# A change to a kernel

A Trainium2 kernel in Tile. Each change is traced through the code before it is run; then its result is given, and at the end why.

## The inputs

From the reference program:

~~~python
D_MODEL = 1024
BATCH = 1
SEQ = 512
DEPTH = 2
GRID_W = 64
CTX_LEN = 256
N_MIXERS = 3
Q_BLOCK = 128
ROPE_THETA = 10000.0
NORM_EPS = 1e-6
N_MOD = 6
MLA_HEADS = 8
MLA_Q_LORA = 512
MLA_KV_LORA = 256
MLA_NOPE = 128
MLA_ROPE = 64
MLA_V = 128
CONV_WIDTH = 3
CONV_DIM = D_MODEL
GQA_HEADS = 16
GQA_KV_HEADS = 8
GQA_HEAD_DIM = 128
MOE_GROUPS = 4
MOE_EXPERTS_PER_GROUP = 8
MOE_EXPERTS = MOE_GROUPS * MOE_EXPERTS_PER_GROUP
MOE_TOP_K = 2
MOE_FF = 512
MOE_BLOCK = 128
kernel_name = "hybrid_mla_conv_gqa_hier_moe_dit"
~~~

The reference program's inputs, by name, type and shape:

~~~text
x: float32 [1, 512, 1024]
c: float32 [1, 1024]
ctx: float32 [1, 256, 1024]
c_ctx: float32 [1024]
w_mod: float32 [2, 1024, 6144]
b_mod: float32 [2, 6144]
norm_mix_g: float32 [2, 1024]
norm_ffn_g: float32 [2, 1024]
mla_w_dq: float32 [1, 1024, 512]
mla_g_q: float32 [1, 512]
mla_w_uq: float32 [1, 512, 1536]
mla_w_dkv: float32 [1, 1024, 320]
mla_g_kv: float32 [1, 256]
mla_w_ukv: float32 [1, 256, 2048]
mla_w_o: float32 [1, 1024, 1024]
conv_w_in: float32 [1, 1024, 3072]
conv_w: float32 [1, 3, 1024]
conv_w_out: float32 [1, 1024, 1024]
gqa_w_qkv: float32 [0, 1024, 4096]
gqa_q_norm_g: float32 [0, 128]
gqa_k_norm_g: float32 [0, 128]
gqa_w_o: float32 [0, 2048, 1024]
moe_w_group: float32 [2, 1024, 4]
moe_b_group: float32 [2, 4]
moe_w_expert: float32 [2, 1024, 32]
moe_b_expert: float32 [2, 32]
moe_w_gate: float32 [2, 32, 1024, 512]
moe_w_up: float32 [2, 32, 1024, 512]
moe_w_down: float32 [2, 32, 512, 1024]
final_norm_g: float32 [1024]
~~~

## The kernel

This version passes the check below. Parts that the changes do not touch are left out, as marked.

~~~python
from contextlib import ExitStack
import numpy as np
import concourse.bass as bass
import concourse.tile as tile
from concourse import mybir
from concourse._compat import with_exitstack
F32 = mybir.dt.float32
F32R = mybir.dt.float32r
BF16 = mybir.dt.bfloat16
I32 = mybir.dt.int32
U32 = mybir.dt.uint32
AF = mybir.ActivationFunctionType
ALU = mybir.AluOpType
AX = mybir.AxisListType.X
PSUM = bass.MemoryType.PSUM
P = 128
D = 1024
SEQ = 512
CTX = 256
NKEY = CTX + SEQ
DEPTH = 2
# ... lines 22 to 27 left out
EXPERTS = 32
FURTHER = 4
LISTS = EXPERTS + FURTHER
GROUPS = 4
PER = 8
FF = 512
SLOTS = 64
# ... lines 35 to 37 left out
NTAB = 5
C_ID = 0
# ... lines 40 to 52 left out
def _constants():
    pos = np.arange(SEQ)
    half = ROPE // 4
    inv = np.float32(THETA) ** (-np.arange(half, dtype=np.float32) / np.float32(half))
    ang = np.stack([(pos // GRID_W), (pos % GRID_W)]).astype(np.float32)[:, :, None] * inv
# ... lines 58 to 77 left out
def backbone(ctx: ExitStack, tc: tile.TileContext, A, out):
    nc = tc.nc
    sync, act, dve, pool, pe = nc.sync, nc.scalar, nc.vector, nc.gpsimd, nc.tensor
    keep = ctx.enter_context(tc.tile_pool(name="keep", bufs=1))
# ... lines 82 to 85 left out
    def wblk(name, dt=F32):
        return ws.tile([P, TILE], dt, tag="w", name=name)
    def ozblk(name, dt=F32R):
        return oz.tile([P, TILE], dt, tag="oz", name=name)
# ... lines 90 to 128 left out
    ident = kc[:, C_ID:C_ID + P]
# ... lines 130 to 136 left out
    mcol = keep.tile([P, DEPTH, 6, 2, 8], F32, name="mcol")
    R = keep.tile([P, 4, EXPERTS, NTAB], BF16, name="R")
    posm = keep.tile([P, 4, EXPERTS], F32, name="posm")
    cnt = keep.tile([P, EXPERTS], F32, name="cnt")
# ... lines 141 to 149 left out
    def mod_finish(psum, macc, l, g):
        nr = 2 if (l, g) == (0, 0) else 1
        tps = psum.tile([P, 4, P], F32, tag="s1", name=f"mtp{l}{g}")
        for q in range(4):
            pe.transpose(tps[:, q, :], macc[:, :, q], ident)
        tv = tps.rearrange("p q (v h s) -> p v h q s", v=2, h=2)
        for r in range(nr):
            dve.tensor_add(
                mcol[:, l, 2 * g:2 * g + 2, r, :].rearrange("p v (h q) -> p v h q", h=2),
# ... lines 159 to 162 left out
    def mod_gain(l, v, nr):
        if v in (1, 4):
            for r in range(nr):
                c = mcol[:, l, v, r, :]
                dve.scalar_tensor_tensor(c, c, 1.0, gcol[l][:, 0 if v == 1 else 1, :], op0=ALU.add, op1=ALU.mult)
    def mod_steps(psum, wacc, l, v, h, blk, by_pool):
# ... lines 169 to 173 left out
        def step(j):
            w, c = mv[j // 4][:, j % 4], lat[:, j:j + 1]
            if j == 0:
                act.activation(wacc, w, AF.Identity, scale=c)
            elif by_pool:
                if j % 2:
                    dve.tensor_scalar_mul(w, w, c)
                else:
                    act.activation(w, w, AF.Identity, scale=c)
# ... lines 183 to 185 left out
        def finish():
            ps = psum.tile([P, 8], F32, tag="s1", name=f"mps{l}{v}{h}")
# ... lines 188 to 191 left out
            dve.tensor_add(mcol[hs, l, v, 0, :], ps[hs], bcol[l][hs, v, :])
# ... lines 193 to 195 left out
    def diag_rows(diag, col, engine=dve):
        engine.tensor_mul(diag.rearrange("k (p j) -> k p j", j=8),
                       ident.unsqueeze(2).to_broadcast([P, P, 8]),
                       col.unsqueeze(1).to_broadcast([P, P, 8]))
    def rstd_of(sp, ss, n, dim, name, within=None):
        if within is None:
            v, s, r, t = (sp.tile([P, n], F32, tag=f"r{k}{n}", bufs=4 if k == "r" else 2, name=name + k) for k in "vsrt")
        else:
            v, s, r, t = (within[:, k * n:(k + 1) * n] for k in range(4))
# ... lines 205 to 214 left out
    def norms(srcs, junk):
# ... lines 216 to 218 left out
        def root(i):
            v = rstd_of(None, nrm[:, 10 * i:10 * i + 2], 2, D, "", nrm[:, 10 * i + 2:])
            r.extend(v[:, k:k + 1] for k in range(2))
# ... lines 222 to 227 left out
    def keep_clock(psum, tag, n, name, after=None):
        ps = psum.tile([P, 512], F32, tag=tag, name=f"idle{name}")
# ... lines 230 to 233 left out
    def transposed(tp, src):
        v = src.rearrange("t (p j) -> t j p", j=8)
        for j in range(8):
            pe.transpose(tp[j // 4][:, j % 4, :], v[:, j, :], ident)
    STEPS = SEQ // SLOTS
    gates, downs, whose = {}, {}, {}
    def of_expert(w, l, e):
        if e < EXPERTS:
            return A[w][l, e]
        return A[w][l, bass.ds(whose[l, e], 1)].rearrange("o k f -> (o k) f")
    def gate_block(l, e, i, b):
        gates[l, e, i] = b.rearrange("p (j f) -> p j f", j=4)
        h = i // 2
        sync.dma_start(gates[l, e, i], of_expert(("moe_w_gate", "moe_w_up")[i % 2], l, e).rearrange(
            "(p j) f -> p j f", j=8)[:, 4 * h:4 * h + 4, :])
    def load_gates(l, n, big):
        if n < 4 * LISTS:
            gate_block(l, n // 4, n % 4, (ozblk if n % 13 in (2, 3) else big)(f"gu{l}_{n}", F32))
    def load_down(l, e, blk=wblk):
        if e < EXPERTS + FURTHER or blk is not wblk:
            downs[l, e] = []
            for h in range(2):
                b = blk(f"d{l}_{e}_{h}").rearrange("p (q f) -> p q f", q=2)
                sync.dma_start(b, of_expert("moe_w_down", l, e)[256 * h:256 * h + 256].rearrange("(q p) f -> p q f", q=2))
                downs[l, e].append(b)
    def wo_half(w, nm, dh, rawblk, blk):
        wv = w.rearrange("(k p) f -> p k f", p=P)
        raws, hi, lo, steps = [], [], [], []
        def load():
            for kh in range(2):
# ... lines 264 to 266 left out
                raws.append(raw)
        def make(kh, k):
            if k == 0:
                hi.append(blk(f"woh{nm}{dh}{kh}", F32R))
                lo.append(blk(f"wol{nm}{dh}{kh}", F32R))
            s = slice(k * 512, (k + 1) * 512)
            split(hi[kh][:, s], lo[kh][:, s], raws[kh][:, s], pool if k % 2 else dve)
        for kh in range(2):
            for k in range(4):
                steps.append(lambda kh=kh, k=k: make(kh, k))
        return load, steps, hi, lo
    def out_projection(psum, sp, l, hi, lo, halves, x, big, within, per_tile, begun):
        g1b = big(f"g1{l}")
        g1, diag = g1b[:, :D], g1b[:, D:]
        diag_rows(diag, mcol[:, l, 2, 0, :])
        n, pending = 0, []
        for dh in range(2):
            wh, wl = halves[dh]
            for t in range(4):
                ps, done = begun.get(n) or (psum.tile([P, 512], F32, tag="s1", name=f"op{l}{dh}{t}"), [])
                for k in range(len(done), 8):
# ... lines 288 to 290 left out
                    within(dh, t, k)
                if n == len(begun) // 2:
                    for h in range(2):
                        gps = psum.tile([P, 512], F32, tag="s1", name=f"g1ps{l}{h}")
                        pe.matmul(gps, ones, diag[:, h * 512:(h + 1) * 512], start=True, stop=True)
                        act.copy(g1[:, h * 512:(h + 1) * 512], gps)
                    diag_rows(diag, mcol[:, l, 5, 0, :], pool)
                if n == 3:
                    gps = psum.tile([P, 512], F32, tag="s1", name=f"g2ps{l}")
# ... lines 300 to 303 left out
                pending.append((ps, t))
# ... lines 305 to 313 left out
    def router_parts(psum, sp, l, x, big):
        NL = GROUPS + EXPERTS
# ... lines 316 to 318 left out
        bias = sp.tile([P, NL], F32, tag="bge", name=f"bge{l}")
        sync.dma_start(bias[:, :GROUPS], A["moe_b_group"][l].partition_broadcast(P))
        sync.dma_start(bias[:, GROUPS:], A["moe_b_expert"][l].partition_broadcast(P))
# ... lines 322 to 327 left out
        tb = big(f"rtmp{l}")
        dve.memset(tb[:, :1], 0.0)
        normed = dram.tile([SEQ, D], F32, name=f"normed{l}")
        def weights():
            ps = psum.tile([P, NL], F32, tag="s1", name=f"shp{l}")
            for j in range(8):
                pe.matmul(ps[:NL, 0:1], wr[:, j, :], mcol[:, l, 3, 0, j:j + 1], start=j == 0, stop=j == 7)
            dg = sp.tile([P, NL], F32, tag="shd", name=f"shd{l}")
            act.copy(dg[:NL, 0:1], ps[:NL, 0:1])
            dve.tensor_scalar_mul(dg[:NL], ident[:NL, :NL], dg[:NL, 0:1])
            for j in range(8):
                dve.tensor_scalar_mul(wr[:, j, :], wr[:, j, :], mcol[:, l, 4, 0, j:j + 1])
            hold["dg"] = dg
        def shifts():
            dg = hold["dg"]
            ps = psum.tile([P, NL], F32, tag="s1", name=f"shb{l}")
            pe.matmul(ps, ones[:NL, :], dg[:NL], start=True, stop=True)
            act.copy(shr, ps)
        def square(t):
            if t == 0:
                xn = [big(f"xn{l}{i}").rearrange("p (b f) -> p b f", b=2) for i in range(2)]
# ... lines 349 to 356 left out
        def turn(t):
            hold[t] = [psum.tile([P, 4, P], F32, tag="s1", name=f"ftp{l}{t}{h}") for h in range(2)]
# ... lines 359 to 363 left out
        def logits(t):
            fT = hold["fT"]
            ps = psum.tile([P, P], F32, tag="s1", name=f"lgp{l}{t}")
# ... lines 367 to 370 left out
        def logits_turn(t):
            lT = hold["lT", t]
            pt = hold["pt", t] = psum.tile([P, NL], F32, tag="s1", name=f"lgt{l}{t}")
            pe.transpose(pt, lT[:NL], ident[:NL, :NL])
        def logits_out(t):
            dve.scalar_tensor_tensor(lg[:, t, :], hold["pt", t], hold["r", t], shr, op0=ALU.mult, op1=ALU.add)
        def exp_tables():
            act.activation(nrm[:, 31:], ones[:, :1], AF.Exp)
        def route():
# ... lines 380 to 410 left out
            keep_clock(psum, "s1", 18, f"a{l}")
# ... lines 412 to 420 left out
            bt = bias.unsqueeze(1).to_broadcast([P, 4, NL])
# ... lines 422 to 431 left out
            keep_clock(psum, "s1", 12, f"q{l}", q.rearrange("p a b -> p (a b)"))
# ... lines 433 to 443 left out
            asg = sp.tile([P, 4, EXPERTS], BF16, tag="asg", name=f"asg{l}")
            ghe = gh.unsqueeze(3).to_broadcast([P, 4, GROUPS, PER])
            dve.tensor_mul(asg.rearrange("p t (g e) -> p t g e", g=GROUPS), deep(q), ghe)
            pp = psum.tile([P, 4, EXPERTS], F32, tag="s1", name=f"pp{l}")
# ... lines 448 to 450 left out
            cp = psum.tile([P, EXPERTS], F32, tag="s1", name=f"cp{l}")
            for u in range(4):
                pe.matmul(cp, ones_b, asg[:, u, :], start=u == 0, stop=u == 3)
            keep_clock(psum, "s1", 10, f"b{l}")
# ... lines 455 to 459 left out
            p1 = new(4, EXPERTS)
# ... lines 461 to 463 left out
            def rest():
# ... lines 465 to 473 left out
                left = q.rearrange("p (t g) e -> p t (g e)", g=GROUPS)
                for n in range(3):
                    dve.tensor_copy(R[:, :, :, 2 + n], left)
                    if n < 2:
                        dve.tensor_sub(left, left, R[:, :, :, 2 + n])
# ... lines 479 to 481 left out
    def moe(l, x, big, normed, weights, gain, start, step, ahead=lambda i: None):
        with ExitStack() as st:
            psum = st.enter_context(tc.tile_pool(name=f"mps{l}", bufs=1, space=PSUM))
            mp = st.enter_context(tc.tile_pool(name=f"mp{l}", bufs=1))
            tA, tB = ozblk(f"mA{l}", F32), ozblk(f"mB{l}", F32)
# ... lines 487 to 491 left out
            xTo = tB[:, 1024:1536].rearrange("p (j s) -> p j s", s=SLOTS)
            ys = tB[:, 1536:2048]
            tab = mp.tile([P, LISTS + 1, 2], F32, name=f"tab{l}")
            rows = mp.tile([P, LISTS // 2 + 1], U32, name=f"rows{l}")
            xgs = big(f"xg{l}").rearrange("p (b f) -> p b f", b=2)
            xgs = [xgs[:, i] for i in range(2)]
            NB = 2
            def onehot(pos, first, nb, tag):
                pt = mp.tile([P, 4, nb, SLOTS], BF16, tag=f"pt{nb}", bufs=nb, name=f"pt{l}_{tag}")
                dve.tensor_tensor(pt, pos.unsqueeze(3).to_broadcast([P, 4, nb, SLOTS]),
                                  iota[:, first:first + SLOTS].unsqueeze(1).unsqueeze(1).to_broadcast([P, 4, nb, SLOTS]),
                                  op=ALU.is_equal)
                return pt
            def table(pt, r, nb, c0, tag, cols=range(NTAB), bank=("xt", 1)):
                tb = psum.tile([P, nb, NTAB], F32, tag=bank[0], bufs=bank[1], name=f"tb{l}_{tag}")
                ks = slice(cols[0], cols[-1] + 1)
                for i in range(nb):
                    for t in range(4):
                        for h in range(2):
                            pe.matmul(tb[64 * h:64 * h + 64, i, ks], pt[:, t, i], r[:, t, i, ks],
                                      start=t == 0, stop=t == 3, tile_position=(0, 64 * h))
                cc = slice(c0, c0 + nb)
                if 0 in cols:
                    dve.tensor_reduce(tab[:, cc, 0], tb[:, :, 0:2], axis=AX, op=ALU.add)
                    dve.tensor_scalar_add(tab[:, cc, 0], tab[:, cc, 0], 4096.0)
                if NTAB - 1 in cols:
                    dve.tensor_reduce(tab[:, cc, 1], tb[:, :, 2:5], axis=AX, op=ALU.add)
            def gather(c, firsts, dst):
                for h in range(2):
                    hs = slice(64 * h, 64 * h + 64)
                    dve.tensor_scalar_min(rows[hs, c:c + 1], tab[hs, firsts[h], 0:1], SEQ - 1.0)
                pool.indirect_dma_start(dst, None, normed[:], bass.IndirectOffsetOnAxis(ap=rows[:, c:c + 1], axis=0))
            def fetch(b, js, bank):
                xt = psum.tile([P, len(js), P], F32, tag=bank, name=f"xt{l}_{b}_{js[0]}")
                v = xgs[b % 2].rearrange("s (p j) -> s j p", j=8)
                for j in js:
                    pe.transpose(xt[:, j - js[0], :], v[:, j, :], ident)
                def out_(engine=act):
                    for j in js:
                        if engine is act:
                            act.activation(xTs[b % 2][:, j], xt[:, j - js[0], :], AF.Identity,
                                           bias=mcol[:, l, 3, 0, j:j + 1], scale=mcol[:, l, 4, 0, j:j + 1])
                        else:
                            dve.tensor_scalar(xTs[b % 2][:, j], xt[:, j - js[0], :], mcol[:, l, 4, 0, j:j + 1],
                                              mcol[:, l, 3, 0, j:j + 1], op0=ALU.mult, op1=ALU.add)
                return out_
            def gate_up(xT, e, gu, between):
                for j in range(8):
                    for s in range(2):
                        pe.matmul(gu[64 * s:64 * s + 64, :], xT[:, j, :], gates[l, e, j // 4 * 2 + s][:, j % 4, :],
                                  start=j == 0, stop=j == 7, tile_position=(0, 64 * s))
                    if j in between:
                        between[j]()
                for i in range(2):
                    cs = slice(i * 256, (i + 1) * 256)
                    act.activation(ys[:64, cs], gu[:64, cs], AF.Silu)
                    dve.tensor_mul(ys[:64, cs], ys[:64, cs], gu[64:, cs])
            def h_T(tag, beside=lambda: None):
                tp = psum.tile([P, 256], F32, tag="ht", name=f"htp{l}_{tag}")
                for i in range(2):
                    for q in (2 * i, 2 * i + 1):
                        pe.transpose(tp[:, q * 64:(q + 1) * 64], ys[:64, q * P:(q + 1) * P], ident[:64, :64])
                    act.copy(hT[:, 128 * i:128 * i + 128], tp[:, 128 * i:128 * i + 128])
                    if i == 0:
                        beside()
            def down(e, y):
                d = downs[l, e]
                for k in range(4):
                    for h in range(2):
                        pe.matmul(y[64 * h:64 * h + 64, :], hT[:, k * 64:(k + 1) * 64], d[k // 2][:, k % 2, 512 * h:512 * h + 512],
                                  start=k == 0, stop=k == 3, tile_position=(0, 64 * h))
            def weighted(y, tw, lo_engine=pool):
                dve.scalar_tensor_tensor(ys, y, tw[:, 1:2], g2, op0=ALU.mult, op1=ALU.mult)
                y0, y1 = yst[:, 0], yst[:, 1]
                act.copy(y0[:64], ys[:64])
                act.copy(y1[64:], ys[64:])
                dve.tensor_scalar(ohs, iota, tw[:, 0:1], None, op0=ALU.is_equal)
                lo_engine.tensor_sub(y0[64:], ys[:64], y0[:64].bitcast(F32))
                dve.tensor_sub(y1[:64], ys[64:], y1[64:].bitcast(F32))
            def combine(ns, tag):
                for n in ns:
                    t, h = n // 2, n % 2
                    cps = psum.tile([P, 512], F32, tag="c", bufs=3, name=f"c{l}_{tag}_{n}")
                    pe.matmul(cps, ohs[:, t * P:(t + 1) * P], yst[:, h], start=True, stop=True)
                    xs = x[t][:, 512 * h:512 * h + 512]
                    dve.tensor_add(xs, xs, cps)
            sc = tB[:, 256:512]
            cur = mp.tile([P, 8], F32, name=f"cur{l}")
            rc = mp.tile([P, 4, 1, NTAB], BF16, name=f"rc{l}")
            posx = mp.tile([P, 4, FURTHER], F32, name=f"posx{l}")
            Rx = mp.tile([P, 4, FURTHER, NTAB], BF16, name=f"Rx{l}")
            owner = mp.tile([1, FURTHER + 1], I32, name=f"owner{l}")
            nov, first = sc[:, :EXPERTS], sc[:, 128:128 + EXPERTS]
            wide_ = tB[:, 1024:1536]
            def count_further():
                th = wide_[:, 256:256 + STEPS]
                cmp = wide_[:, :EXPERTS * STEPS].rearrange("p (e s) -> p e s", s=STEPS)
                a, b = sc[:, 32:80], sc[:, 80:128]
                def counted():
                    dve.tensor_scalar(th, iota[:, :STEPS], float(SLOTS), float(SLOTS), op0=ALU.mult, op1=ALU.add)
                    dve.tensor_tensor(cmp, cnt.unsqueeze(2).to_broadcast([P, EXPERTS, STEPS]),
                                      th.unsqueeze(1).to_broadcast([P, EXPERTS, STEPS]), op=ALU.is_gt)
                    dve.memset(sc[:, 32:128], 0.0)
                    dve.tensor_reduce(nov, cmp, axis=AX, op=ALU.add)
                def placed():
                    u, v = a, b
                    dve.tensor_copy(u[:, 16:], nov)
                    for d in (1, 2, 4, 8, 16):
                        dve.tensor_add(v[:, 16:], u[:, 16:], u[:, 16 - d:48 - d])
                        u, v = v, u
                    dve.tensor_sub(first, u[:, 16:], nov)
                    dve.tensor_copy(novi, u[:1, 47:48])
                    dve.tensor_copy(Rx[:, :, :, :2], R[:, :, :FURTHER, :2])
                return [counted, placed]
            def select(ks, n, pos, r, own):
                d = sc[:, 160:160 + n * EXPERTS].rearrange("p (k e) -> p k e", e=EXPERTS)
                m = wide_[:, 256:256 + n * EXPERTS].rearrange("p (k e) -> p k e", e=EXPERTS)
                f = sc[:, 224:224 + n]
                g = sc[:, 228:228 + n]
                g4 = sc[:, 160:160 + 4 * n].rearrange("p (t k) -> p t k", t=4)
                prod = wide_[:, :4 * n * EXPERTS].rearrange("p (t k e) -> p t k e", t=4, e=EXPERTS)
                full = [P, n, EXPERTS]
                def which():
                    dve.tensor_tensor(d, ks.unsqueeze(2).to_broadcast(full), first.unsqueeze(1).to_broadcast(full), op=ALU.subtract)
                    dve.tensor_tensor(m, d, nov.unsqueeze(1).to_broadcast(full), op=ALU.is_lt)
                    dve.scalar_tensor_tensor(m, d, 0.0, m, op0=ALU.is_ge, op1=ALU.mult)
                    dve.tensor_mul(d, d, m)
                    dve.tensor_reduce(f, d, axis=AX, op=ALU.add)
                    dve.tensor_scalar(f, f, float(SLOTS), SLOTS + 1.0, op0=ALU.mult, op1=ALU.add)
                    dve.tensor_mul(d, m, iota[:, :EXPERTS].unsqueeze(1).to_broadcast(full))
                    dve.tensor_reduce(g, d, axis=AX, op=ALU.add)
                    dve.tensor_copy(own, g[:1])
                def places():
                    for t in range(4):
                        dve.scalar_tensor_tensor(prod[:, t], posm[:, t, :].unsqueeze(1).to_broadcast(full), 1.0, m,
                                                 op0=ALU.add, op1=ALU.mult)
                    dve.tensor_reduce(pos, prod, axis=AX, op=ALU.add)
                    for t in range(4):
                        dve.tensor_sub(pos[:, t], pos[:, t], f)
                def part(c):
                    for t in range(4):
                        dve.tensor_mul(prod[:, t], R[:, t, :, c].unsqueeze(1).to_broadcast(full), m)
# ... lines 634 to 673 stand in the diff
                pos, r = of[:, :, at:at + NB], rs_of[:, :, at:at + NB, :]
                pts[b] = onehot(pos, 0, NB, f"b{b}")
                def rest(cols=range(NTAB)):
                    table(pts[b], r, NB, b * NB, f"b{b}c{cols[0]}", cols)
                    if 0 in cols:
                        gather(b, (b * NB, b * NB + 1), xgs[b % 2])
                return rest
            act.copy(g2, gain)
            for n in range(9, 11):
                load_gates(l, n, big)
            rest = [tables(b) for b in range(2)]
            rest[0](range(2))
            keep_clock(psum, "gu", 12, f"e{l}")
            weights()
            for n in range(11, 13):
                load_gates(l, n, big)
            for h in range(2):
                fetch(0, range(4 * h, 4 * h + 4), ("o", "xt")[h])((act, dve)[h])
            rest[0](range(2, NTAB))
            rest[1]()
# ... lines 694 to 700 stand in the diff
                gate_up(xTs[b % 2][:, :, SLOTS * i:SLOTS * i + SLOTS], e, gu, between)
# ... lines 702 to 708 stand in the diff
                evac()
                if e > 1 and few:
                    few.pop(0)()
                down(e, y)
            few = count_further()
# ... lines 714 to 719 stand in the diff
                after = tables(b + 2) if e % 2 == 0 and b + 2 < LISTS // NB else lambda: None
                expert(e, y)
                weighted(y, tab[:, e], dve if e == LISTS - 1 else pool)
                after()
                if e == EXPERTS - 6:
# ... lines 725 to 733 stand in the diff
                    for t in range(4):
                        combine((2 * t, 2 * t + 1), e)
                        if l == 0:
                            keep_clock(psum, "o", 2, f"c{l}{t}")
                        if t:
                            step(t - 1)
                    step(3)
                    if l == 0:
                        keep_clock(psum, "o", 8, f"d{l}")
                for n in range(4 * e + 13, 4 * e + 17):
                    load_gates(l, n, big)
                if e + 3 < LISTS - 1:
# ... lines 746 to 753 stand in the diff
    class _PS:
        def __init__(self, singles, doubles=None):
            self.singles, self.doubles, self.n = list(singles), doubles, 0
        def tile(self, shape, dt, tag, name):
            if tag == "s2":
                return self.doubles.tile(shape, dt, tag=tag, name=name, bufs=1)
            at = self.n % sum(b for _, b in self.singles)
            self.n += 1
            for p, bufs in self.singles:
                if at < bufs:
                    return p.tile(shape, dt, tag=tag, name=name, bufs=bufs)
                at -= bufs
    st_ps, st_s2 = ExitStack(), ExitStack()
    singles = st_ps.enter_context(tc.tile_pool(name="ps0", bufs=1, space=PSUM))
    ps0 = _PS([(singles, 6)], st_s2.enter_context(tc.tile_pool(name="ps0d", bufs=1, space=PSUM)))
    ckT = [kv.tile([P, 2, NKEY], F32R, name=f"ckT{i}") for i in range(2)]
    kA = kv.tile([P, NKEY], F32R, name="kA")
    kB = kv.tile([P, NKEY], F32R, name="kB")
    kq = kv.tile([P, C_ALL - C_START], F32, name="kq")
    rq = kv.tile([P, 2, 4], F32, name="rq")
    cqT = [xblk(f"cqT{i}", F32R).rearrange("p (j t) -> p j t", j=4) for i in range(2)]
    raws, uq, ukv = {}, {}, {}
    def load_pair(hp):
        a, b = wblk(f"wu{hp}")[:, :8 * QW], wblk(f"wk{hp}")[:, :1024]
        sync.dma_start(a.rearrange("p (j f) -> p j f", j=4),
                       A["mla_w_uq"][0].rearrange("(j p) f -> p j f", p=P)[:, :, hp * 2 * QW:(hp + 1) * 2 * QW])
        sync.dma_start(b.rearrange("p (j f) -> p j f", j=2),
                       A["mla_w_ukv"][0].rearrange("(j p) f -> p j f", p=P)[:, :, hp * 512:(hp + 1) * 512])
        raws[hp] = (a, b)
    def split_q(hp):
        a = raws[hp][0]
        uH, uL = wblk(f"uH{hp}", F32R)[:, :8 * QW], wblk(f"uL{hp}", F32R)[:, :8 * QW]
        av = a.rearrange("p (j h c) -> p j h c", j=4, h=2)
        uH, uL = (x.rearrange("p (j g c) -> p j g c", j=4, g=3) for x in (uH, uL))
        for j in range(4):
            split(uH[:, j, 2, :].rearrange("p (h c) -> p h c", h=2), uL[:, j, 2, :].rearrange("p (h c) -> p h c", h=2),
                  av[:, j, :, NOPE:], dve)
            split(uH[:, j, 0:2, :], uL[:, j, 0:2, :], av[:, j, :, :NOPE], pool)
        uq[hp] = (uH, uL)
    def split_kv(hp):
        b = raws[hp][1]
        kvS = wblk(f"kvS{hp}", F32R)
        for j in range(2):
            s = slice(j * 512, (j + 1) * 512)
            split(kvS[:, s], kvS[:, 1024 + j * 512:1024 + (j + 1) * 512], b[:, s], pool if hp else dve)
        ukv[hp] = kvS.rearrange("p (w j h s c) -> p w j h s c", w=2, j=2, h=2, s=2)
    with st_c:
        sp = cp_
        cx = wblk("cx").rearrange("p (t d) -> p t d", t=2)
        for t in range(2):
            sync.dma_start(cx[:, t], A["ctx"][0, t * P:(t + 1) * P])
        mv = [mod_load(0, 0, j, wblk) for j in range(2)]
        gq = sp.tile([P, 4], F32, name="gq")
        with nc.allow_non_contiguous_dma(reason="512 gains, 3 x 1024 taps"):
            sync.dma_start(gq, A["mla_g_q"][0].rearrange("(m p) -> p m", p=P))
            sync.dma_start(cw, A["conv_w"][0].rearrange("w (m p) -> p w m", p=P))
        for l in range(DEPTH):
            load_columns(l, kv, sync)
        mv += [mod_load(0, 0, j, ozblk if j > 4 else wblk) for j in range(2, 8)]
        wdkv, wdq = [], []
        for h in range(2):
            raw = wblk(f"wdkv{h}")[:, :4 * KW].rearrange("p (j f) -> p j f", j=4)
            sync.dma_start(raw, A["mla_w_dkv"][0].rearrange("(p j) f -> p j f", j=8)[:, 4 * h:4 * h + 4, :])
            wdkv.append(raw)
        for h in range(2):
            raw = wblk(f"wdq{h}").rearrange("p (j f) -> p j f", j=4)
            sync.dma_start(raw, A["mla_w_dq"][0].rearrange("(p j) f -> p j f", j=8)[:, 4 * h:4 * h + 4, :])
            wdq.append(raw)
# ... lines 822 to 831 left out
        dve.tensor_copy(R[:, :, :, 0], kc[:, C_PIDX:C_PIDX + 1].unsqueeze(1).to_broadcast([P, 4, EXPERTS]))
        dve.tensor_copy(R[:, :, :, 1], kc[:, C_TIDX:C_TIDX + 4].unsqueeze(2).to_broadcast([P, 4, EXPERTS]))
        xsrc = x0 + [cx[:, 0], cx[:, 1]]
        xss, xr, xtp = [], [], []
        def x_square(i):
            xss.append(sp.tile([P, 1], F32, tag="xss", bufs=4, name=f"xss{i}"))
            sq_sum(xss[i], xsrc[i], D, junk)
        def x_root(i):
            xr.append(rstd_of(sp, xss[i], 1, D, f"xr{i}"))
        def x_turn(i):
            v = xsrc[i].rearrange("t (p j) -> t j p", j=8)
            xtp.append([ps0.tile([P, 4, P], F32, tag="s1", name=f"xtp{i}{h}") for h in range(2)])
            for j in range(8):
                pe.transpose(xtp[i][j // 4][:, j % 4, :], v[:, j, :], ident)
# ... lines 846 to 873 left out
        aHl = [ozblk(f"aHl{i}").rearrange("p (j t) -> p j t", j=4) for i in range(2)]
        aLl = [ozblk(f"aLl{i}").rearrange("p (j t) -> p j t", j=4) for i in range(2)]
        aHc = eblk("aHc").rearrange("p (j t) -> p j t", j=8)
        aLc = eblk("aLc").rearrange("p (j t) -> p j t", j=8)
        wkS = [wblk(f"wkS{n}", F32R)[:, :6 * KW].rearrange("p (w j f) -> p w j f", w=2, j=3) for n in range(3)]
        wqS = []
        def mod_x(raw, r, j):
            dve.tensor_scalar(raw, raw, mcol[:, 0, 1, r, j:j + 1], mcol[:, 0, 0, r, j:j + 1], op0=ALU.mult, op1=ALU.add)
        def split_wk(j):
            split(wkS[j // 3][:, 0, j % 3], wkS[j // 3][:, 1, j % 3], wdkv[j // 4][:, j % 4], pool)
        def split_wq(j):
            if j % 2 == 0:
                wqS.append(eblk(f"wqS{j // 2}").rearrange("p (w j f) -> p w j f", w=2, j=2))
# ... lines 887 to 925 left out
        def ckv_T(t):
            tp = ps0.tile([P, 2, 2 * P], F32, tag="s1", name=f"cktp{t}")
            for i in range(2):
                for j in range(2):
                    pe.transpose(tp[:, j, i * P:(i + 1) * P], ckn[t + i][:, j * P:(j + 1) * P], ident)
# ... lines 931 to 953 left out
        def cq_evac(m):
            act.activation(cqT[0][:, m, :], cq[m], AF.Identity, scale=gq[:, m:m + 1])
# ... lines 956 to 993 left out
        for t in range(6):
            pe.transpose(kps[:, t * P:(t + 1) * P], kpe[:, t].rearrange("t c i -> t (c i)"), ident)
# ... lines 996 to 1004 left out
        for i in range(2):
            dve.tensor_scalar(rq[:, i], r, scale * (1 - 2 * i), 0.0, op0=ALU.mult, op1=ALU.add)
    with tc.tile_pool(name="att", bufs=1) as sp:
# ... lines 1008 to 1017 left out
        def late(copy, rest):
            if copy is not None:
                lates[0].append(copy)
            lates[1].append(rest)
# ... lines 1022 to 1062 left out
        def values(hp, n):
# ... lines 1064 to 1067 left out
            ps = ps0.tile([P, 2, 2, P], F32, tag="s1", name=f"v{hp}_{n}")
# ... lines 1069 to 1113 left out
        def soft(u, s, m):
            p = sp.tile([P, NKEY], F32, tag="p", bufs=2, name=f"p{u}")
            sm = small[:, 2 + u % 2:3 + u % 2]
            act.activation(p, s[:, :NKEY], AF.Exp, bias=m, scale=rq[:, 0, u % 4:u % 4 + 1], accum_out=sm)
# ... lines 1118 to 1123 left out
        def prob_T(u):
# ... lines 1125 to 1129 left out
            for k3 in range(2):
                tp = ps0.tile([P, 3, P], F32, tag="s1", name=f"ptp{u}{k3}")
                for k in range(3):
                    pe.transpose(tp[:, k, :], p[:, (3 * k3 + k) * P:(3 * k3 + k + 1) * P], ident)
                t = pT[u // 2][k3]
                out_.append((t[:, 0, :, qq], t[:, 1, :, qq], tp))
            return out_
        avs = {}
        def attend(f, part):
# ... lines 1139 to 1147 left out
            if h % 2 == 0 and f % 2 == 0:
                oT[h // 2] = ozblk(f"oT{h // 2}").rearrange("p (w h t) -> p w h t", w=2, h=2)
# ... lines 1150 to 1161 left out
        for hp in range(4):
            u = 8 * hp
            side[u].append(lambda hp=hp: values(hp, 1))
            side[u].append(lambda hp=hp: values(hp, 2))
            side[u + 1].append(lambda h=2 * hp + 1: q_nope(h))
            side[u + 2].append(lambda h=2 * hp + 1: keys(h))
            if hp < 3:
                side[u].insert(0, lambda hp=hp: load_pair(hp + 1))
                side[u + 2].append(lambda hp=hp: split_q(hp + 1))
                side[u + 3].append(lambda hp=hp: rope_a(hp + 1))
                side[u + 3].append(lambda hp=hp: split_kv(hp + 1))
                side[u + 4].append(lambda hp=hp: q_nope(2 * hp + 2))
                side[u + 5].append(lambda hp=hp: rope_b(hp + 1))
                side[u + 5].append(lambda hp=hp: keys(2 * hp + 2))
                side[u + 6].append(lambda hp=hp: rope_c(hp + 1))
                side[u + 6].append(lambda hp=hp: values(hp + 1, 0))
        WO_AT = {27: (0, 1, 2), 28: (3, 4, 5), 29: (6, 7)}
        EARLY = {28: ((0, (0, 1)),), 29: ((0, (2, 3)),), 30: ((0, (4, 5)),), 31: ((1, (0, 1, 2)),), 32: ((1, (3, 4, 5)),)}
        def early(t, ks_):
# ... lines 1181 to 1183 left out
            for k in ks_:
# ... lines 1185 to 1187 left out
                done.append(k)
        waccs = (wacc, iota)
        def mod_blk(i):
            return lambda name: (ozblk(name, F32) if i < 7 or name[-1] == "0" and i < 11 else
                                 wblk(name) if i < 11 else xblk(name))
        halves = [mod_steps(ps0, waccs[i % 2], *lv, i % 2, mod_blk(i), True)
                  for i, lv in enumerate((l, v) for l, v in [(0, v) for v in range(2, 6)] + [(1, v) for v in range(2)]
                                         for _ in range(2))]
        for n in range(96):
            u = 1 + n * 30 // 96
            if n % 4 == 0:
                side[max(u - 2, 0)].append(lambda n=n: halves[n // 8][0](n % 8 // 4))
            mods[u].append(lambda n=n: halves[n // 8][1](n % 8))
# ... lines 1201 to 1207 left out
        for u in range(32 + 1):
# ... lines 1209 to 1228 left out
            if u == 25:
                wo[0] = wo_half(A["mla_w_o"][0], 0, 0, wblk, wblk)
                wo[0][0]()
            if u == 30:
                wo[1] = wo_half(A["mla_w_o"][0], 0, 1, wblk, lambda name, dt: big(name, dt))
# ... lines 1234 to 1245 left out
    ps0 = _PS([(singles, 6), (st_ps.enter_context(tc.tile_pool(name="psb", bufs=1, space=PSUM)), 2)])
    sync.dma_start(iota, A["consts"][:, C_IOTA:C_IOTA + SEQ])
    bigp = ctx.enter_context(tc.tile_pool(name="big", bufs=12))
    def big(name, dt=F32):
        return bigp.tile([P, TILE * 4 // mybir.dt.size(dt)], dt, tag="blk", name=name)
    def finish_mixer(psum, sp, l, hi, lo, w, first_half, x, second=None, begun={}):
        if second is None:
            second = wo_half(w, l, 1, wblk, big)
            second[0]()
        _, steps1, h1, l1 = second
        (square, root, scaled, turn, turned, logits, logits_turn, logits_out, route, normed, weights,
         shifts, exp_tables) = router_parts(psum, sp, l, x, big)
        work = list(steps1)
        def within(dh, t, k):
# ... lines 1260 to 1269 left out
        def per_tile(dh, t):
            if dh == 0:
                for f in work[2 * t:2 * t + 2]:
                    f()
                if t == 1:
                    for n in range(2):
                        load_gates(l, n, big)
# ... lines 1277 to 1280 left out
                if t == 3:
                    load_down(l, 0)
                    load_down(l, 1)
                    load_down(l, 2)
# ... lines 1285 to 1298 left out
        gain = out_projection(psum, sp, l, hi, lo, ((first_half[2], first_half[3]), (h1, l1)), x, big, within, per_tile, begun)
        for n in range(2, 8):
            load_gates(l, n, big)
        rest = route()
        load_gates(l, 8, big)
        return normed, rest, gain
    with tc.tile_pool(name="sm0", bufs=1) as sp:
# ... lines 1306 to 1310 left out
    def load_in(mq, s):
        for h in range(2):
            raw = wblk(f"wi{mq}{s}{h}")
# ... lines 1314 to 1316 left out
    def split_in(mm, s, first=dve):
        w = big(f"wis{mm}{s}", F32R).rearrange("p (w j c) -> p w j c", w=2, j=8)
# ... lines 1319 to 1322 left out
    def ahead(i):
        load_in(0, (1, 2, 0)[i])
        if i == 2:
            split_in(0, 1, pool)
    junk = big("junk1").rearrange("p (b f) -> p b f", b=2)
    ry, start, step, last = norms(x1, lambda i: junk[:, i % 2])
    moe(0, x1, big, normed, rest, gain, start, step, ahead)
    with tc.tile_pool(name="ps1", bufs=1, space=PSUM) as psum_:
        ps1 = _PS([(psum_, 8)])
        with tc.tile_pool(name="sm1", bufs=1) as sp:
            load_columns(1, sp, sync)
            aH = [big(f"a1H{i}", F32R).rearrange("p (j t) -> p j t", j=4) for i in range(2)]
            aL = [big(f"a1L{i}", F32R).rearrange("p (j t) -> p j t", j=4) for i in range(2)]
            xT1 = [big(f"x1T{i}").rearrange("p (j t) -> p j t", j=4) for i in range(2)]
            tps, nd = {}, {}
            def scaling(i):
                nd[i] = sp.tile([P, P], F32, tag="nd", bufs=4, name=f"nd{i}")
                dve.tensor_scalar_mul(nd[i], ident, ry[i])
# ... lines 1341 to 1346 left out
            def turned(q):
                ts = slice(2 * q * P, (2 * q + 2) * P)
                for k in range(4):
                    for j in (2 * k, 2 * k + 1):
                        o, sc, sh = xT1[j // 4][:, j % 4, ts], mcol[:, 1, 1, 0, j:j + 1], mcol[:, 1, 0, 0, j:j + 1]
                        if k % 2 == 0:
                            act.activation(o, tps[q][k][:, j % 2, :], AF.Identity, bias=sh, scale=sc)
# ... lines 1354 to 1372 left out
            def load_half(i):
                halves[i] = mod_steps(ps1, wacc, 1, 2 + i // 2, i % 2, big, False)
# ... lines 1375 to 1377 left out
            for mm in range(8):
# ... lines 1379 to 1382 left out
                if mm % 2 == 0:
                    zT[mm // 2] = ozblk(f"zT{mm // 2}").rearrange("p (w h t) -> p w h t", w=2, h=2)
# ... lines 1385 to 1408 left out
                if mm == 6:
                    wo1 = wo_half(A["conv_w_out"][0], 1, 0, wblk, wblk)
# ... lines 1411 to 1426 left out
        with tc.tile_pool(name="sm1b", bufs=1) as sp:
            normed, rest, gain = finish_mixer(ps1, sp, 1, lambda k: zT[k // 2][:, 0, k % 2, :], lambda k: zT[k // 2][:, 1, k % 2, :],
                         A["conv_w_out"][0], wo1, x1)
    ob = [big(f"o{i}").rearrange("p (b f) -> p b f", b=2) for i in range(2)]
    junk2 = big("junk2").rearrange("p (b f) -> p b f", b=2)
    fgr = wblk("fgr")[:, :D]
# ... lines 1433 to 1440 left out
    moe(1, x1, big, normed, rest, gain, begin, step_out)
    last()
    for t in range(4):
        o = ob[t // 2][:, t % 2]
        if t < 3:
            act.activation(o, o, AF.Identity, scale=ro[t])
# ... lines 1447 to 1472 left out
~~~

## The check

Each version is built for the chip and then run in the instruction-level simulator with its race detector on. The run must end, and the outputs must be finite and agree with the reference within bounds. A version can fail by a data race, a semaphore race, a deadlock, NaN or inf, wrong values, a read of memory that it has not written, or a refusal by the build. The simulator fills memory that was never written with NaN and refuses most reads of bytes that still belong to an earlier tile. Tile gives a tile its slot at its first write; tiles of one tag take their slots in the order in which the code first writes them, while other ready work may be reordered; a deadlock over slots is found when the kernel is built.

## Change 1, to the kernel above

~~~diff
--- before.py
+++ after.py
@@ -634,40 +634,46 @@
                     dve.tensor_reduce(g4, prod, axis=AX, op=ALU.add)
                     dve.tensor_copy(r[:, :, :, c], g4)
                 return [which, places] + [lambda c=c: part(c) for c in range(2, NTAB)]
+            kx, posn = cur[:, :1], cur[:, 4:8].rearrange("p (t k) -> p t k", k=1)
+            def next_block():
+                return select(kx, 1, posn, rc, owner[:, FURTHER:])
+            def next_expert():
+                whose[l, LISTS] = nc.values_load(owner[0:1, FURTHER:FURTHER + 1], engines=(mybir.EngineType.SP,),
+                                                 min_val=0, max_val=EXPERTS - 1)
+            def next_rows(tag):
+                table(onehot(posn, 0, 1, tag), rc, 1, LISTS, tag)
+                gather(LISTS // 2, (LISTS, LISTS), xgs[0])
+            def block(tag):
+                combine(range(8), f"x{tag}")
+                v = xgs[0].rearrange("s (p j) -> s j p", j=8)
+                xTo = wide_.rearrange("p (j s) -> p j s", s=SLOTS)
+                for h in range(2):
+                    tx = psum.tile([P, 4, SLOTS], F32, tag=("o", "xt")[h], name=f"tx{l}_{tag}{h}")
+                    for j in range(4):
+                        pe.transpose(tx[:, j], v[:64, 4 * h + j, :], ident[:64, :64])
+                    for j in range(4):
+                        act.activation(xTo[:, 4 * h + j, :], tx[:, j], AF.Identity, bias=mcol[:, l, 3, 0, 4 * h + j:4 * h + j + 1],
+                                       scale=mcol[:, l, 4, 0, 4 * h + j:4 * h + j + 1])
+                gu = psum.tile([P, 512], F32, tag="gu", name=f"gux{l}{tag}")
+                gate_up(xTo, LISTS, gu, {})
+                h_T(f"x{tag}")
+                y = psum.tile([P, 512], F32, tag="y", name=f"yx{l}{tag}")
+                down(LISTS, y)
+                weighted(y, tab[:, LISTS], dve)
             def beyond():
-                k, pos = cur[:, :1], cur[:, 4:8].rearrange("p (t k) -> p t k", k=1)
-                dve.memset(k, FURTHER - 1.0)
-                dve.tensor_copy(rc[:, :, 0], R[:, :, 0])
                 nv = nc.values_load(novi[0:1, 0:1], min_val=0, max_val=2 * STEPS)
-                with tc.For_i(FURTHER, nv, 1):
-                    e = LISTS
-                    dve.tensor_scalar_add(k, k, 1.0)
-                    for f in select(k, 1, pos, rc, owner[:, FURTHER:]):
-                        f()
-                    whose[l, e] = nc.values_load(owner[0:1, FURTHER:FURTHER + 1], engines=(mybir.EngineType.SP,),
-                                                 min_val=0, max_val=EXPERTS - 1)
-                    for i in range(4):
-                        gate_block(l, e, i, big(f"gx{l}_{i}"))
-                    load_down(l, e, big)
-                    pt = onehot(pos, 0, 1, "x")
-                    table(pt, rc, 1, LISTS, "x")
-                    gather(LISTS // 2, (LISTS, LISTS), xgs[0])
-                    v = xgs[0].rearrange("s (p j) -> s j p", j=8)
-                    xTo = wide_.rearrange("p (j s) -> p j s", s=SLOTS)
-                    for h in range(2):
-                        tx = psum.tile([P, 4, SLOTS], F32, tag=("o", "xt")[h], name=f"tx{l}_{h}")
-                        for j in range(4):
-                            pe.transpose(tx[:, j], v[:64, 4 * h + j, :], ident[:64, :64])
-                        for j in range(4):
-                            act.activation(xTo[:, 4 * h + j, :], tx[:, j], AF.Identity, bias=mcol[:, l, 3, 0, 4 * h + j:4 * h + j + 1],
-                                           scale=mcol[:, l, 4, 0, 4 * h + j:4 * h + j + 1])
-                    gu = psum.tile([P, 512], F32, tag="gu", name=f"gux{l}")
-                    gate_up(xTo, e, gu, {})
-                    h_T("x")
-                    y = psum.tile([P, 512], F32, tag="y", name=f"yx{l}")
-                    down(e, y)
-                    weighted(y, tab[:, LISTS], dve)
-                    combine(range(8), "x")
+                with tc.If(nv > FURTHER):
+                    block("a")
+                    with tc.For_i(FURTHER + 1, nv, 1):
+                        dve.tensor_scalar_add(kx, kx, 1.0)
+                        for f in next_block():
+                            f()
+                        next_expert()
+                        for i in range(4):
+                            gate_block(l, LISTS, i, big(f"gx{l}_{i}"))
+                        load_down(l, LISTS, big)
+                        next_rows("x")
+                        block("b")
             pts = {}
             def tables(b):
                 of, rs_of, at = (posm, R, b * NB) if b * NB < EXPERTS else (posx, Rx, b * NB - EXPERTS)
@@ -694,7 +700,7 @@
             def expert(e, y):
                 b, i = e // NB, e % NB
                 between = {}
-                if 0 < e < LISTS - 1:
+                if e:
                     between[3] = lambda: combine(range(3), f"{e - 1}")
                     between[5] = lambda: combine(range(3, 6), f"{e - 1}")
                 gu = psum.tile([P, 512], F32, tag="gu", name=f"gu{l}_{e}")
@@ -702,7 +708,7 @@
                 evac = lambda: None
                 if b + 1 < LISTS // NB:
                     evac = fetch(b + 1, range(4 * i, 4 * i + 4), ("xt", "o")[i])
-                within = 0 < e < LISTS - 1
+                within = e > 0
                 if within:
                     combine(range(6, 7), f"{e - 1}")
                 h_T(f"{e}", lambda: combine(range(7, 8), f"{e - 1}") if within else None)
@@ -714,6 +720,9 @@
             for k in range(0, FURTHER, 2):
                 ks = slice(k, k + 2)
                 few += select(iota[:, ks], 2, posx[:, :, ks], Rx[:, :, ks], owner[:, ks])
+            dve.memset(kx, float(FURTHER))
+            dve.tensor_copy(rc[:, :, 0], R[:, :, 0])
+            few += next_block()
             for e in range(LISTS):
                 b = e // NB
                 y = psum.tile([P, 512], F32, tag="y", name=f"y{l}_{e}")
@@ -725,9 +734,13 @@
                     for k in range(FURTHER):
                         whose[l, EXPERTS + k] = nc.values_load(owner[0:1, k:k + 1], engines=(mybir.EngineType.SP,),
                                                                min_val=0, max_val=EXPERTS - 1)
+                    next_expert()
+                if e == LISTS - 4:
+                    next_rows("a")
                 if e == LISTS - 2:
-                    combine(range(8), e)
+                    ahead(0)
                     beyond()
+                    ahead(1)
                 if e == LISTS - 1:
                     start()
                     ahead(2)
@@ -746,8 +759,10 @@
                     load_down(l, e + 3)
                 elif e == LISTS - 3:
                     load_down(l, LISTS - 1)
-                if LISTS - 3 <= e < LISTS - 1:
-                    ahead(e - LISTS + 3)
+                if e == LISTS - 3:
+                    for i in range(4):
+                        gate_block(l, LISTS, i, big(f"gx{l}_{i}") if i < 2 else ozblk(f"gx{l}_{i}", F32))
+                    load_down(l, LISTS, lambda name: wblk(name))
     QW = NOPE + ROPE
     KW = KVL + ROPE
     scale = float(QW ** -0.5)
~~~

### Trace

1. The diff, hunk by hunk.
- Hunk 1: splits the body of `beyond` into `next_block`, `next_expert`, `next_rows` and `block`. `combine(range(8))` moves to the head of `block`. Adds `tc.If(nv > FURTHER)` round `block("a")` and a `For_i(FURTHER + 1, nv, 1)`. Touches `cur`, `rc`, `owner[:, 4:]`, `tab[:, 36]`, `rows[:, 18]`, `xgs[0]`, `wide_`, PSUM tags o, xt, gu, ht, y, c.
- Hunks 2 and 3: expert 35 now also combines the previous `yst`/`ohs` inside itself.
- Hunk 4: `kx = 4.0` and the `rc` copy move before the expert loop; five `select` steps join `few`.
- Hunk 5: `next_expert()` at e = 26, `next_rows("a")` at e = 32; at e = 34 the unconditional combine goes, and `ahead(0)`, `ahead(1)` surround `beyond()`.
- Hunk 6: at e = 33 weights of list 36 load into two "blk", two "oz" and two "w" tiles.

2. Is each list combined exactly once? Constants: LISTS = 36, FURTHER = 4.
- nv ≤ 4: the If is skipped, `yst`/`ohs` hold list 34, and expert 35 combines 0..2, 3..5, 6, 7 through `if e:` and `within`.
- nv = 5: `block("a")` combines 34 and computes further block 4; the loop from 5 to 5 is empty; expert 35 combines block 4.
- nv = 7: trips 5 and 6 set `kx` to 5 and 6, and each combines its predecessor first.
Expert 35 runs `combine(range(7, 8))` inside `h_T`, before `weighted` rewrites `yst`. Every path counts once.

3. When do the new `few` steps run? The list was 2 + 5 + 5 = 12 and is now 17. `if e > 1 and few: few.pop(0)()` pops index n at e = n + 2. So `which` runs at e = 14, `places` at 15, and `part(2..4)` at 16..18. `owner[:, 4]` is written at e = 14 and loaded at e = 26. `posn` and `rc` are complete at e = 18 and read at e = 32. Writers precede readers.

4. Does the early `rc` copy read written bytes? `dve.tensor_copy(rc[:, :, 0], R[:, :, 0])` reads all five columns. Columns 0 and 1 come from the start of the kernel. Columns 2..4 come from `rest()`, called as `weights()` ahead of `rest[0](range(2, NTAB))`, which is before this line. The scratch `m` in `wide_[:, 256:288]` must last from e = 14 to 18; `prod` for n = 1 covers `wide_[:, :128]`, so it does not overlap. The definition of `xTs` is left out; this hunk uses the same `wide_` bytes as the earlier selects.

5. Is the prefetch safe when nv ≤ 4? With `ks` = 4, `d = 4 - first` is below `nov` for no expert, so `m` = 0. Then `f` = 0·64 + 65 = 65, `g` = 0, owner 0, and `pos` = −65. The one-hot is zero, `tab[:, 36, 0]` = 4096, and `tensor_scalar_min` clamps the row to 511. The gather and the weight loads of expert 0 stay in bounds.

6. Is `xgs[0]` free at e = 32? The last even block is b = 16, gathered by `tables(16)` at e = 28. `fetch(16, ...)` reads it during e = 30 and 31. At e = 32, `b + 2 = 18 < 18` is false, so no gather competes. Block 17 uses `xgs[1]`. `rows` has 19 columns and `tab` 37, so indices 18 and 36 fit. The "xt" bank at e = 32: `fetch(17, range(4))` is evacuated before `table` writes its tile, and `tb` is reduced at once.

7. Tag "oz" at e = 33. `load_gates` uses `ozblk` for `n % 13 in (2, 3)`. Trip e loads n = 4e+13..4e+16. Hits near the end are n = 119, 120 (lists 29, 30), n = 132, 133 (list 33, loaded at e = 29, 30) and, had it existed, n = 145, 146. The new i = 2, 3 are exactly n = 146, 147 in that numbering, and i = 0, 1 are n = 144, 145. The two new tiles follow 132 and 133, which `gate_up` of list 33 releases before this point of trip 33. With `tA`, `tB` that is four live "oz" tiles, the count already held at n = 132, 133. No growth.

8. Tag "blk", `bufs=12`. A window of 13 gate tiles has 2 in "oz" and 11 in "blk", plus `xg`. At the end of trip 33, lists 34 and 35 hold n = 136..143: residues 6..12 and 0, all "blk", 8 tiles. The two new ones make 10, `xg` makes 11, and `junk1` is first written by `step(0)` at e = 35. This fits in 12 on the printed tiles. In the loop body `gx0..3` and two down tiles need 6 "blk" slots while list 35 holds 4 (n = 140..143) and `xg` 1: 11, as the body before. List 34's four are released by expert 34. The prefetched two are read in `block("a")`, inside the same If that encloses the loop. If Tile frees an outer tile only when the enclosing If ends, the body needs 4 + 1 + 2 + 6 = 13 slots of 12. No printed line shows when that release falls.

9. Step 8 leaves out long-lived "blk" tiles. For l = 1, `ob[0]`, `ob[1]`, `junk2` are written in `begin`/`step_out`, left out, called at e = 35. `gain` is copied to `g2` at the start. None adds at e = 34 on the printed lines. Inside the If, list 36's two tiles have their last reader in `gate_up` of `block("a")`, ahead of the `For_i` in program order. By data flow alone the count is 11.

10. Tag "w". The pool size is left out. Before: trip 33 held downs 34 and 35 (4 tiles) and `ahead(0)` (2); trip 34 ran `beyond` with downs 35 and `ahead(0)` live, 4 tiles. Now trip 33 holds downs 34, 35, 36, six tiles, like the steady state of three lists. At trip 34, `ahead(0)` writes two more after downs 34 is released: downs 35, downs 36, `ahead(0)`, again six. `ahead(1)` needs downs 36 released, which happens after the If; then `ahead(2)` follows downs 35. Six throughout, as before. No cycle.

11. Names after the branch. The loop rebinds `gates[l, 36, i]`, `downs[l, 36]` and `whose[l, 36]` after `block("a")` has been traced with the prefetched tiles. `load_down(l, LISTS, lambda ...)` passes `blk is not wblk`, so it loads. The first `whose[l, 36]` is used on SP at e = 33, after e = 26; five values are live on SP rather than four. The loop's rewrite of `owner[:, 4]` comes after that register load was consumed by DMAs that `block("a")` waits on.

12. Weighing. Arithmetic, first writes and the "oz" and "w" counts close. The open points are the 13-of-12 count of step 8, which needs a late release that no printed line shows, and the `For_i` nested in `tc.If`, whose lowering is not printed. The riskiest new access is the gather into `xgs[0]` at e = 32 with an empty block, closed by `tensor_scalar_min(..., SEQ - 1.0)` and by `fetch(16)` ending at e = 31. The forecast is a pass, with a slot deadlock at build as the next most likely result.

Verdict before the run: it passes the check (chance of passing: 57 in 100).

### Result

The version deadlocked.

~~~text
DeadlockException: Deadlock detected!
Tile gx0_0_7831 (needed by I-7686, BassTileConditionalBlock from kernel.py::665) is waiting for a slot of tag 'blk' of pool 'big' (bufs=12); only 7 of that tag's slots are held (by gu0_140_7402, gu0_141_7503, gu0_142_7505, gu0_143_7507, gx0_0_7589, gx0_1_7591, xg0_3879), but this control-flow block can't start until as many are free as its body uses.
If the tiles on a line above must be live at the same time, raise bufs= for their tag or give some of them another tag.
  line 1483, in kernel: with tile.TileContext(nc) as tc:
~~~

## Trying a fix

Step 8 found this fault in its late-release case. The four `gu0_140..143`, `gx0_0`, `gx0_1` and `xg0` are the 7 held; the body needs 6, and 7 + 6 exceeds `bufs=12`. The loop's `gate_block` must reuse the prefetched tiles.

~~~diff
--- before.py
+++ after.py
@@ -671,5 +671,5 @@
                         next_expert()
                         for i in range(4):
-                            gate_block(l, LISTS, i, big(f"gx{l}_{i}"))
+                            gate_block(l, LISTS, i, gates[l, LISTS, i].rearrange("p j f -> p (j f)"))
                         load_down(l, LISTS, big)
                         next_rows("x")
~~~

The loop writes its four gate blocks into the tiles that `block("a")` has finished reading, so the body asks for only the two down tiles: 7 + 2 = 9 of 12. The "oz" and "w" tiles are already held across the If. The new risk is a write in the loop over an outer tile; `xgs[0]` is rewritten the same way. A fault in the prefetch or in the nested loop, hidden until now, is the larger doubt, and a pass is likelier. Chance of passing: 77 in 100.

The patched version passed the check.

The run confirms that the build gets past the block's entry and that the version with the nested loop passes the check. No printed line shows whether the check's inputs make the nested loop run a trip. The patched version was not run on a chip. The patch cures the fault by removing demand. The first trip's gate loads are now ordered after `gate_up` of `block("a")`, whose tiles they overwrite. "must reuse" is too strong: one slot was short, and reusing `downs[l, LISTS]` in the loop instead gives 7 + 4 = 11.

## Why change 1 failed

The deciding rule comes from the message: a control-flow block cannot start until as many slots of a tag are free as its body uses, slots that its own tiles already hold aside. The readers of the prefetched pair stand inside the If, so they free nothing before its entry.

The same six allocations stood in the `For_i` of the kernel before the change. No prefetch existed there, so 5 + 6 = 11 fitted.

On a chip. The build stops while the instructions are being ordered, so no program exists and nothing reaches a chip.

The trace in hindsight. Step 8 formed the right sum but tied it to a late release. Step 9 then set it aside: "By data flow alone the count is 11." That assumed, unchecked, that slots freed by `gate_up` in `block("a")` can go to tiles written later in the same If.

Tile schedules a `tc.If` body as one discrete unit. The code shows the readers of the prefetched pair and the six `big` allocations under the same `tc.If`, so the count belonged at its entry. Step 12 ranked 13 of 12 below a pass without any line that closes it.

The other open point of step 12, `For_i` nested in `tc.If`, remains in the patched version, which passes.

To carry over. When tiles are held at the entry of a control-flow block whose body first writes further tiles of the same tag, add the slots held there to those that these further tiles need, nested blocks included, and compare with `bufs`. Give no credit for a tile written before the block whose last read lies inside it.
